# A change to a kernel

A Trainium2 kernel in raw Bass. Each change is traced through the code before it is run; then its result is given, and at the end why.

## The inputs

From the reference program:

~~~python
D_MODEL = 1024
BATCH = 1
SEQ = 1024
DEPTH = 1
N_MIXERS = 2
N_CONV_LAYERS = (DEPTH + N_MIXERS - 1) // N_MIXERS
N_ATTN_LAYERS = DEPTH // N_MIXERS
CONV_KERNEL = 31
CONV_EXPAND = 2
HEAD_DIM = 128
HEADS_PER_GROUP = D_MODEL // HEAD_DIM
DILATED_GROUPS = ((128, 1), (512, 4), (2048, 16))
N_GROUPS = len(DILATED_GROUPS)
N_TOTAL_HEADS = N_GROUPS * HEADS_PER_GROUP
GROUP_WIDTH = HEADS_PER_GROUP * HEAD_DIM
QKV_WIDTH = N_GROUPS * 3 * GROUP_WIDTH
BLOCK = 128
ALIBI_MAX = 8.0
D_FF = 2816
FFN_KERNEL = 3
EPS = 1e-6
kernel_name = "hybrid_conformer_dilated_attn_convffn"
_drawn_inputs = setup_inputs
def setup_inputs(seed: int = 0) -> dict:
    key = jax.random.key(seed)
    ks = jax.random.split(key, 24)
    f32 = jnp.float32
    nrm = lambda k, shape, scale: jax.random.normal(k, shape, f32) * scale
    D, Lc, La = D_MODEL, N_CONV_LAYERS, N_ATTN_LAYERS
    return {
        "x": jax.random.normal(ks[0], (BATCH, SEQ, D), f32),
        "norm_mix": 1.0 + nrm(ks[1], (DEPTH, D), 0.02),
        "norm_ffn": 1.0 + nrm(ks[2], (DEPTH, D), 0.02),
        "cm_w_in": nrm(ks[3], (Lc, D, CONV_EXPAND * D), D ** -0.5),
        "cm_b_in": nrm(ks[4], (Lc, CONV_EXPAND * D), 0.02),
        "cm_dw": nrm(ks[5], (Lc, CONV_KERNEL, D), CONV_KERNEL ** -0.5),
        "cm_dw_b": nrm(ks[6], (Lc, D), 0.02),
        "cm_ln_g": 1.0 + nrm(ks[7], (Lc, D), 0.02),
        "cm_ln_b": nrm(ks[8], (Lc, D), 0.02),
        "cm_w_out": nrm(ks[9], (Lc, D, D), D ** -0.5),
        "cm_b_out": nrm(ks[10], (Lc, D), 0.02),
        "at_w_qkv": nrm(ks[11], (La, D, QKV_WIDTH), D ** -0.5),
        "at_q_norm": 1.0 + nrm(ks[12], (La, N_TOTAL_HEADS, HEAD_DIM), 0.02),
        "at_k_norm": 1.0 + nrm(ks[13], (La, N_TOTAL_HEADS, HEAD_DIM), 0.02),
        "at_w_out": nrm(ks[14], (La, GROUP_WIDTH, D), GROUP_WIDTH ** -0.5),
        "ff_w_up": nrm(ks[15], (DEPTH, D, 2 * D_FF), D ** -0.5),
        "ff_dw": nrm(ks[16], (DEPTH, FFN_KERNEL, 2 * D_FF), FFN_KERNEL ** -0.5),
        "ff_dw_b": nrm(ks[17], (DEPTH, 2 * D_FF), 0.02),
        "ff_w_down": nrm(ks[18], (DEPTH, D_FF, D), D_FF ** -0.5),
    }
def setup_inputs(seed=0):
    import zlib
    import numpy as np
    out = dict(_drawn_inputs(seed))
    spreads = {}
    factors = {'norm_mix': 4.163,
     'norm_ffn': 4.129,
     'cm_b_in': 4.276,
     'cm_ln_g': 4.179,
     'cm_ln_b': 5.058,
     'cm_b_out': 3.004,
     'ff_dw_b': 4.381,
     'cm_dw_b': 5.21}
    for name, (base, spread) in spreads.items():
        noise = np.random.default_rng([zlib.crc32(name.encode()), seed]).standard_normal(out[name].shape)
        drawn = base * np.exp(spread * noise) if base else spread * noise
        out[name] = __import__('jax').numpy.asarray(drawn.astype(out[name].dtype))
    for name, factor in factors.items():
        out[name] = (out[name] * factor).astype(out[name].dtype)
    return out
~~~

## The kernel

This version passes the check below. Parts that the changes do not touch are left out, as marked.

~~~python
from contextlib import ExitStack
import concourse.bass as bass
from concourse import mybir
F32 = mybir.dt.float32
F32R = mybir.dt.float32r
ALU = mybir.AluOpType
ACT = mybir.ActivationFunctionType
P = 128
EPS = 1e-6
HI, LO = 0, 1
def conformer_ffn(nc, x, norm_mix, norm_ffn, w_in, b_in, dw, dw_b, ln_g, ln_b, w_out, b_out,
                  w_up, ff_dw, ff_dw_b, w_down, out):
    SEQ, D = x.shape
    KT = D // P
    HALF = 512
    NH = SEQ // HALF
    TH = HALF // P
    NT = SEQ // P
    TAPS = dw.shape[0]
    PAD = TAPS - 1
    FFK = ff_dw.shape[0]
    FF = w_down.shape[0]
    NP = FF // P
# ... lines 24 to 33 stand in the diff
    w_in_v = w_in.rearrange("(k p) n -> p k n", p=P)
    w_out_v = w_out.rearrange("(k p) n -> p k n", p=P)
    w_up_v = w_up.rearrange("(k p) n -> p k n", p=P)
    w_down_v = w_down.rearrange("(k p) n -> p k n", p=P)
    ctx = ExitStack()
    with ctx:
        def sb(name, shape, dt=F32):
            return ctx.enter_context(nc.sbuf_tensor(name, shape, dt))
        def sem(name):
            return ctx.enter_context(nc.semaphore(name))
        ITEM = KT * 2 * P
        W = PAD + HALF
        work_at = nc.sbuf_base + -nc.sbuf_base % 32
        work = sb("work", [P, 14336])
        hT = sb("hT", [P, NH, 2, KT, HALF], F32R)
        u_all = sb("u_all", [P, NH * KT * W])
        raw = sb("raw", [P, 2, ITEM])
        wsp = sb("wsp", [P, 2, 2, ITEM], F32R)
        cols = sb("cols", [P, 480])
# ... lines 53 to 59 stand in the diff
            size = 4
            for n in shape[1:]:
                size *= n
            assert byte + size <= 14336 * 4
            return nc.alloc_sbuf_tensor_at(name, shape, dt, offset=work_at + byte)
# ... lines 65 to 84 stand in the diff
            return raw[:, n % 2, :].rearrange("p (k g c) -> p k g c", k=KT, g=2)
        def wtile(slot, part, k, g):
            o = (k * 2 + g) * P
            return wsp[:, slot, part, o:o + P]
        C_DW, C_FF = 0, TAPS * KT
        C_NMIX = C_FF + (FFK + 1) * 2 * NP
        C_NFFN, C_BIN, C_DWB, C_LNG, C_LNB = (C_NMIX + KT * n for n in (1, 2, 4, 5, 6))
        NCOLS = C_LNB + KT
        assert NCOLS == 480
        def col(n):
            return cols[:, n:n + 1]
        ssq, rms, rrms, eps = small[:, 0:NT], small[:, 8:16], small[:, 16:24], small[:, 24:25]
        ps = ctx.enter_context(nc.psum_tensor("ps", [P, 8, HALF], F32))
        B_G, B_A, B_CONV, B_T, B_DOWN = 0, 2, 4, 4, 4
        B_MEAN, B_VAR = (6, 3), (7, 2)
        B_UPG, B_UPV, B_LOOP = 0, 1, 2
# ... lines 101 to 108 left out
        raw_hi, raw_lo = sem("raw_hi"), sem("raw_lo")
        squared, rms_ready, rrms_ready, diag_ready = (
            sem("squared"), sem("rms_ready"), sem("rrms_ready"), sem("diag_ready"))
        turned, h_hi, h_lo = sem("turned"), sem("h_hi"), sem("h_lo")
        g_done, a_done, sig_done, glu_done = sem("g_done"), sem("a_done"), sem("sig_done"), sem("glu_done")
        tap_done = [sem("tap_done0"), sem("tap_done1")]
        conv_joined, prod_ready, pool_tap = sem("conv_joined"), sem("prod_ready"), sem("pool_tap")
        mean_done, centred, sq_done, var_added, std_done, rstd_done, scaled = (
            sem("mean_done"), sem("centred"), sem("sq_done"), sem("var_added"), sem("std_done"),
            sem("rstd_done"), sem("scaled"))
        z_hi, z_full, z_lo = sem("z_hi"), sem("z_full"), sem("z_lo")
        out_read, out_done, x2_done = sem("out_read"), sem("out_done"), sem("x2_done")
        upg_done, upv_done, down_done, added = sem("upg_done"), sem("upv_done"), sem("down_done"), sem("added")
        g_first, g_second, g_taps, v_first, v_second, v_taps = (
# ... lines 123 to 131 stand in the diff
        F1 = last0 + 5
        I_FFN = (F0, F1)
        I_END = F1 + 2 + 3 * (NQ - 1)
        def item_ready(eng, n):
            eng.wait_ge(raw_loaded[n % 2], (n // 2 + 1) * 32)
        unit_at, taps_at, n_joined = {}, [0, 0], 0
        for units in CHAINS:
            if len(units) == 2:
                for i in range(2):
                    taps_at[i] += TAPS
                    unit_at[units[i]] = (tap_done[i], taps_at[i])
            else:
                taps_at = [taps_at[0] + (TAPS + 1) // 2, taps_at[1] + TAPS // 2]
                n_joined += 1
# ... lines 146 to 156 stand in the diff
            def load_pair(par, w, c, gap):
                for g in range(2):
                    sp.dma_start(raw_pair(par)[:, :, g, :], w[:, :, bass.ds(c + g * gap, P)]).then_inc(
                        raw_loaded[par % 2], 16)
            def load_in(par, c):
                sp.dma_start(raw_pair(par)[:, :, 0, :], w_in_v[:, :, bass.ds(c * P + D, P)]).then_inc(raw_loaded[par % 2], 16)
                sp.dma_start(raw_pair(par)[:, :, 1, :], w_in_v[:, :, bass.ds(c * P, P)]).then_inc(raw_loaded[par % 2], 16)
# ... lines 164 to 173 left out
            def raw_free(n):
                sp.wait_ge(raw_lo, n - 1)
            for t in range(TH):
                sp.dma_start(x_in[:, t, :], x_v[t]).then_inc(x_loaded[t], 16)
            load_in(0, 0)
            for t in range(TH, NT):
                sp.dma_start(x_in[:, t, :], x_v[t]).then_inc(x_loaded[t], 16)
            load_in(1, 1)
            with sp.Fori(0, (KT - 2) // 2) as i:
# ... lines 183 to 188 stand in the diff
                             b_out[:, c * 512:(c + 1) * 512]).then_inc(raw_loaded[I_BOUT % 2], 16)
# ... lines 190 to 198 stand in the diff
                    raw_free(F + p)
                    load_pair(F + p, w_up_v, p * P, FF)
                if h == 1:
                    sp.wait_ge(added, NQ * TH)
                    for t in range(TH):
                        sp.dma_start(out_v[t], x2[0][:, t, :]).then_inc(stored, 16)
# ... lines 205 to 231 left out
        def _(pool):
# ... lines 233 to 239 left out
            nc.gpsimd.memset(u[0][:, :, 0:PAD], 0.0).then_inc(pad_ready, 1)
            def split_lo(n, lo, src, hi):
                pool.wait_ge(raw_hi, n + 1)
                nc.gpsimd.tensor_tensor(lo, src, hi.bitcast(F32), ALU.subtract).then_inc(raw_lo, 1)
            def split_slot(n, par, slot):
# ... lines 245 to 296 stand in the diff
        @block.scalar
        def _(a):
# ... lines 299 to 315 left out
            def split_hi(n, dst, src=None):
                item_ready(a, n)
                src = raw[:, n % 2, :] if src is None else src
                nc.scalar.activation(dst, src, ACT.Copy).then_inc(raw_hi, 1)
            def square(n_before, t, src, junk, waits):
                for w, value in waits:
                    a.wait_ge(w, value)
                if n_before:
                    a.wait_ge(squared, n_before)
                nc.scalar.activation(junk, src, ACT.Square, accum_out=ssq[:, t:t + 1]).then_inc(squared, 1)
# ... lines 326 to 329 left out
            def turned_hi(stage, slot, gain):
                for k in range(KT):
                    n = stage * KT + k
                    a.wait_ge(turned, n + 1)
                    nc.scalar.activation(hT[:, slot, HI, k, :], ps[:, B_T + n % 4, :], ACT.Copy,
                                         scale=col(gain + k)).then_inc(h_hi, 1)
# ... lines 336 to 340 left out
            split_hi(0, wsp[:, 0, HI, :])
            a.wait_ge(cols_ready, 1)
            turned_hi(0, 0, C_NMIX)
# ... lines 344 to 349 stand in the diff
                    a.wait_ge(g_done, c * NH + h + 1)
                    if c:
                        a.wait_ge(glu_done, (c - 1) * NH + 1 + h)
                    nc.scalar.activation(sig[:, h, :], ps[:, B_G + h, :], ACT.Sigmoid,
                                         bias=col(C_BIN + KT + c)).then_inc(sig_done, 1)
            product_at = [0]
            def products(count):
                for i in range(product_at[0], product_at[0] + count):
                    n, j = divmod(i, TAPS)
                    c, h = POOL_UNITS[n]
                    if j == 0:
                        a.wait_ge(glu_done, NH * c + h + 1)
                    if j >= RING:
                        a.wait_ge(pool_tap, n * (TAPS - 1) + max(j - RING, 1))
                    elif n:
                        a.wait_ge(pool_tap, n * (TAPS - 1))
                    src, w = u[h][:, c, j:j + HALF], col(C_DW + j * KT + c)
                    if j == 0:
                        ins = nc.scalar.activation(ring[:, 0, :], src, ACT.Identity, scale=w, bias=col(C_DWB + c))
                    else:
# ... lines 370 to 399 stand in the diff
                                         bias=col(C_LNB + k)).then_inc(signal, 1)
# ... lines 401 to 431 stand in the diff
                                                        (1, B_UPV, upv_done, y_v, v_first, act_lo)):
                    a.wait_ge(done, n + 1)
# ... lines 434 to 456 left out
            def group(h, q, s, i=0, work=(), last=False):
                n = I_FFN[h] + 2 + 3 * s
                pair(h, q * 2, 0, (s + 1) % 2, down_next=item(n + 2, i))
                if work:
                    work[0]()
                pair(h, q * 2 + 1, 1, (s + 1) % 2, other_next=item(n + 3, i),
                     own_next=None if last else item(n + 4, i))
                if work:
                    work[1]()
            def first_pairs(h):
                pair(h, 0, 0, 0)
# ... lines 468 to 485 stand in the diff
            first_pairs(1)
            with a.Fori(0, (NQ - 3) // 2) as i:
# ... lines 488 to 492 left out
        def _(dve):
            v = nc.vector
            def diagonals(stage, h, waits):
                dve.wait_ge(rms_ready, stage + 1)
                v.reciprocal(rrms[:, h * TH:(h + 1) * TH], rms[:, h * TH:(h + 1) * TH]).then_inc(rrms_ready, 1)
                for w, value in waits:
# ... lines 499 to 505 stand in the diff
                for k in range(KT):
                    n = stage * KT + k
                    dve.wait_ge(h_hi, n + 1)
# ... lines 509 to 525 stand in the diff
                units = CHAINS[n]
                if len(units) == 2:
                    chains = [(unit, range(TAPS)) for unit in units]
                else:
                    chains = [(units[0], range(0, TAPS, 2)), (units[0], range(1, TAPS, 2))]
                for step in range(len(chains[0][1])):
                    for i, ((c, h), taps) in enumerate(chains):
                        if step >= len(taps):
                            continue
                        j = taps[step]
# ... lines 536 to 542 stand in the diff
                        src, w = u[h][:, c, j:j + HALF], col(C_DW + j * KT + c)
                        if j == 0:
                            ins = v.tensor_scalar(acc, src, w, col(C_DWB + c), ALU.mult, ALU.add)
# ... lines 546 to 556 stand in the diff
                        taps_done[i] += 1
                    for work in (hooks or {}).get(step, ()):
# ... lines 559 to 567 stand in the diff
                for c in conv_order[h]:
                    v.tensor_tensor(u[h][:, c, PAD:], u[h][:, c, PAD:], ps[:, B_MEAN[h], :],
# ... lines 570 to 583 stand in the diff
                dve.wait_ge(out_done, h * DH * TH + i + 1)
                dve.wait_ge(x_again[h], 16)
                x2_t = x2[h][:, t, d * 512:(d + 1) * 512]
                v.tensor_tensor(x2_t, x2_t, ps[:, t, :], ALU.add).then_inc(x2_done, 1)
            dve.wait_ge(cols_turned, 1)
            v.tensor_copy(cols[:, :], ps[:, 0, 0:NCOLS]).then_inc(cols_ready, 1)
            dve.wait_ge(ident_ready, 1)
            diagonals(0, 0, [(cols_ready, 1)])
            turned_lo(0, 0, C_NMIX)
            diagonals(1, 1, [(turned, KT)])
# ... lines 594 to 615 stand in the diff
                w1 = cols[:, bass.ds(f + (C_FF + 2 * NP), 1)]
                w0 = cols[:, bass.ds(f + C_FF, 1)]
                dve.wait_ge(first, n + 1)
                def tap(dst, src, w):
                    return v.scalar_tensor_tensor(out=dst, in0=src, scalar=w, in1=dst, op0=ALU.mult, op1=ALU.add)
# ... lines 621 to 650 left out
            def group(h, q, s, conv_taps=lambda n: None, between=lambda: None):
                pair(h, q * 2, 0, (s + 1) % 2, conv_taps=conv_taps)
                between()
                pair(h, q * 2 + 1, 1, (s + 1) % 2, down_of=q + (h * NQ - 1), conv_taps=conv_taps)
            ffn_input(0)
            pair(0, 0, 0, 0)
            pair(0, 1, 1, 0)
            with dve.Fori(0, NI) as i:
# ... lines 659 to 675 stand in the diff
            centre(1)
            group(0, NQ - 2, 2 * NI, between=lambda: scale(1))
# ... lines 678 to 692 left out
        def _(pe):
            mm = nc.tensor.matmul
            PASSES = ((HI, HI), (HI, LO), (LO, HI))
            def turn(stage, src):
                pe.wait_ge(diag_ready, stage + 1)
                for k in range(KT):
                    n = stage * KT + k
                    if n >= 4:
# ... lines 701 to 707 stand in the diff
                    if each is not None:
                        pe.wait_ge(h_lo, each + k + 1)
                    for n, (pw, px) in enumerate(PASSES):
# ... lines 711 to 722 stand in the diff
            for r, k in enumerate((P, TAPS * KT - P, 4 * NP, 4 * NP, 7 * KT)):
                ins = nc.tensor.transpose(ps[:, 0, at:at + k], rows[0:k, r, :], ident[0:k, 0:k])
                at += k
# ... lines 726 to 741 stand in the diff
                    pe.wait_ge(s, value)
                    ins = mm(ps[:, B_MEAN[h], :], ones[:, :], u[h][:, c, PAD:], start=(n == 0), stop=(n == KT - 1))
                ins.then_inc(mean_done, 1)
# ... lines 745 to 751 stand in the diff
                    d, kh = divmod(i, 2)
                    pe.wait_ge(raw_lo, n + 1)
# ... lines 754 to 765 stand in the diff
                        if kh:
                            for part in (HI, LO):
                                ins = mm(ps[:, t, :], one_row[:, :], b_row[:, part, d * 512:(d + 1) * 512],
# ... lines 769 to 775 stand in the diff
                    if t >= t_free:
                        pe.wait_ge(added, n * TH + (t - 1))
                    for b in range(DH):
# ... lines 779 to 783 left out
                    ins.then_inc(down_done, 1)
            def in_wd(part, o):
                return wd[:, part, o:o + 512]
            def up_pair(n, item_, slot):
# ... lines 788 to 794 stand in the diff
                pe.wait_ge(raw_lo, item_ + 3)
                down(q + (h * NQ - 1), s % 2, in_wd)
            def first_pairs(h):
# ... lines 798 to 805 stand in the diff
                for s in range(2):
                    group(0, i * 2 + (s + 1), i * 6 + (F0 + 2 + 3 * s), s)
# ... lines 808 to 840 left out
~~~

## The check

Each version is built for the chip and then run in the instruction-level simulator with its race detector on. The run must end, and the outputs must be finite and agree with the reference within bounds. A version can fail by a data race, a semaphore race, a deadlock, NaN or inf, wrong values, a read of memory that it has not written, or a refusal by the build. The simulator fills memory that was never written with NaN and refuses most reads of bytes that still belong to an earlier tile. The race detector takes semaphore waits and drains, with what follows from them, as order. Queue order serves between TensorE's matmuls and transposes, except in the row-tile case below; on another engine it does not order a compute instruction's write after an earlier compute instruction's read, whatever the distance. It also counts as data races, when nothing orders them, two engines on one PSUM bank and 32-partition quadrant, reads included; two matmuls from different row tiles of one tiling mode into one bank and quadrant; and two Pool instructions in which different Q7 cores both read or both write the same 16 partitions, the cores being counted from each operand's start partition. A wait on an engine's compute instruction covers its earlier compute instructions. Most reads of SBUF or PSUM bytes last written under another tensor's name are refused, padding included.

## Change 1, to the kernel above

~~~diff
--- before.py
+++ after.py
@@ -24,10 +24,12 @@
     NQ = NP // 2
     DH = D // 512
     assert NH == 2 and KT == 8 and DH == 2 and FFK == 3 and NP == 22
-    CHAINS = [((0, 0), (0, 1)), ((1, 0), (1, 1)), ((3, 0), (4, 0)), ((6, 0),), ((7, 0),), ((3, 1),)]
-    POOL_UNITS = [(2, 0), (5, 0), (2, 1)]
+    CHAINS = [((0, 0),), ((2, 0),), ((3, 0), (5, 0)), ((6, 0), (7, 0)), ((0, 1), (1, 1))]
+    POOL_UNITS = [(1, 0), (4, 0), (2, 1), (3, 1)]
     LOOP_FIRST = 4
-    RING = 4
+    RING = 3
+    TAPS_BEFORE, TAPS_A_TURN = 3, 6
+    assert TAPS_BEFORE % RING == 0 and TAPS_A_TURN % RING == 0
     NI = (NQ - 3) // 2
     x_v = x.rearrange("(t p) d -> t p d", p=P)
     out_v = out.rearrange("(t p) d -> t p d", p=P)
@@ -53,7 +55,7 @@
         ident = sb("ident", [P, P])
         ones = sb("ones", [P, P])
         one_row = sb("one_row", [1, P], F32R)
-        diag_acc = sb("diag_acc", [P, HALF])
+        acc_sum = sb("acc_sum", [P, HALF])
         small = sb("small", [P, 32])
         tails = sb("tails", [P, 2 * NP * (FFK - 1)])
         def over(byte, name, shape, dt=F32):
@@ -65,20 +67,18 @@
         x_in = over(0, "x_in", [P, NT, D])
         rows = over(32768, "rows", [P, 5, P])
         sig = over(53248, "sig", [P, NH, HALF])
-        odd_sum = over(32768, "odd_sum", [P, HALF])
+        diag = over(32768, "diag", [P, HALF])
         act = over(0, "act", [P, 2, 2, 2, HALF], F32R)
         wd = over(16384, "wd", [P, 2, ITEM], F32R)
         y_g = over(32768, "y_g", [P, HALF])
         y_v = over(34816, "y_v", [P, HALF])
-        sq = over(36864, "sq", [P, 2, HALF])
-        std = over(40960, "std", [P, HALF])
-        rstd = over(43008, "rstd", [P, HALF])
         ring = over(36864, "ring", [P, RING, HALF])
+        norm = [over(at, f"norm{h}", [P, 4, HALF]) for h, at in enumerate((0, 36864))]
         b_row = over(45056, "b_row", [1, 2, D], F32R)
         u = [u_all[:, h * KT * W:(h + 1) * KT * W].rearrange("p (k s) -> p k s", k=KT) for h in range(NH)]
         x2 = [u_all[:, h * KT * W:h * KT * W + TH * D].rearrange("p (t d) -> p t d", t=TH) for h in range(NH)]
         sig_flat = sig[:, :, :].rearrange("p h s -> p (h s)")
-        sq_flat = sq[:, :, :].rearrange("p h s -> p (h s)")
+        junk = [norm[h][:, 0:2, :].rearrange("p n s -> p (n s)") for h in range(NH)]
         def banks(b):
             return ps[:, b:b + 2, :].rearrange("p b s -> p (b s)")
         def raw_pair(n):
@@ -123,9 +123,10 @@
             sem("g_first"), sem("g_second"), sem("g_taps"), sem("v_first"), sem("v_second"), sem("v_taps"))
         silu_done, prod_done, act_hi, act_lo = (
             sem("silu_done"), sem("prod_done"), sem("act_hi"), sem("act_lo"))
-        I_BOUT = KT
+        I_BOUT = 2 * KT - 1
         I_OUT = (tuple(range(I_BOUT + 1, I_BOUT + 5)), )
-        F0 = I_BOUT + 5
+        I_IN_LAST = I_BOUT + 5
+        F0 = I_IN_LAST + 1
         last0 = F0 + 2 + 3 * (NQ - 1)
         I_OUT += ((last0, last0 + 1, last0 + 3, last0 + 4), )
         I_DOWN_LAST = last0 + 2
@@ -146,11 +147,16 @@
                 unit_at[units[0]] = (conv_joined, n_joined)
         for n, unit in enumerate(POOL_UNITS):
             unit_at[unit] = (pool_tap, (TAPS - 1) * (n + 1))
+        LOOP_TAPS, LOOP_JOINED = tuple(taps_at), n_joined
         for n in range(NI):
-            unit_at[(LOOP_FIRST + n, 1)] = (tap_done[0], taps_at[0] + TAPS * (n + 1))
+            unit_at[(LOOP_FIRST + n, 1)] = (conv_joined, n_joined + n + 1)
         assert len(unit_at) == KT * NH
-        LOOP_TAPS = taps_at[0]
-        conv_order = [(0, 1, 3, 4, 2, 5, 6, 7), tuple(range(KT))]
+        conv_order = [(0, 1, 2, 3, 5, 6, 7, 4), (0, 1, 2, 4, 5, 6, 7, 3)]
+        A_UNIT = TAPS - 1
+        def tap_cut(n):
+            return min(max(5 * (n - 2), 0), 2 * TAPS - 2)
+        def out_slot(h, i):
+            return (i + 1 - h) % 2
         block = ctx.enter_context(nc.Block())
         @block.sync
         def _(sp):
@@ -183,6 +189,12 @@
                 for j in range(2):
                     raw_free(i * 2 + (2 + j))
                     load_in(j, i * 2 + (2 + j))
+            with sp.Fori(0, (KT - 2) // 2) as i:
+                for j in range(2):
+                    raw_free(i * 2 + (KT + j))
+                    load_in(j, i * 2 + j)
+            raw_free(2 * KT - 2)
+            load_in(2 * KT - 2, KT - 2)
             raw_free(I_BOUT)
             for c in range(2):
                 sp.dma_start(raw[0:1, I_BOUT % 2, c * 512:(c + 1) * 512],
@@ -190,9 +202,11 @@
             for i, n in enumerate(I_OUT[0]):
                 raw_free(n)
                 load_out(n, i)
-                if i == 1:
+                if i == 2:
                     sp.wait_ge(z_lo, KT)
                     sp.dma_start(x2[0], x_v[0:TH].rearrange("t p d -> p t d")).then_inc(x_again[0], 16)
+            raw_free(I_IN_LAST)
+            load_in(I_IN_LAST, KT - 1)
             def ffn_loads(h):
                 F = I_FFN[h]
                 for p in range(2):
@@ -245,52 +259,60 @@
                 split_lo(n, wsp[:, slot, LO, :], raw[:, par % 2, :], wsp[:, slot, HI, :])
             def split_down(n, par):
                 split_lo(n, wd[:, LO, :], raw[:, par % 2, :], wd[:, HI, :])
+            def tap(unit, j, turn=0):
+                c, h = POOL_UNITS[unit]
+                pool.wait_ge(prod_ready, turn * TAPS_A_TURN + (unit * TAPS + j + 1))
+                if unit or j > 1:
+                    pool.wait_ge(pool_tap, turn * TAPS_A_TURN + (unit * A_UNIT + j - 1))
+                before = ring[:, 0, :] if j == 1 else acc_sum[:, :]
+                dst = u[h][:, c, PAD:] if j == TAPS - 1 else acc_sum[:, :]
+                nc.gpsimd.tensor_tensor(dst, before, ring[:, j % RING, :], ALU.add).then_inc(pool_tap, 1)
             def taps(unit, first, last):
-                c, h = POOL_UNITS[unit]
                 for j in range(max(first, 1), last):
-                    pool.wait_ge(prod_ready, unit * TAPS + j + 1)
-                    done = unit * (TAPS - 1) + j - 1
-                    if done:
-                        pool.wait_ge(pool_tap, done)
-                    before = ring[:, 0, :] if j == 1 else diag_acc[:, :]
-                    dst = u[h][:, c, PAD:] if j == TAPS - 1 else diag_acc[:, :]
-                    nc.gpsimd.tensor_tensor(dst, before, ring[:, j % RING, :], ALU.add).then_inc(pool_tap, 1)
-            for n in range(4):
+                    tap(unit, j)
+            for n in range(2 * KT - 1):
                 split_slot(n, n, n % 2)
-            pool.wait_ge(turned, 2 * KT)
-            taps(0, 0, 10)
-            split_slot(4, 4, 0)
-            taps(0, 10, 22)
-            split_slot(5, 5, 1)
-            taps(0, 22, TAPS)
-            split_slot(6, 6, 0)
-            taps(1, 0, 10)
-            split_slot(7, 7, 1)
+                for i in range(tap_cut(n - 1), tap_cut(n)):
+                    if i % TAPS:
+                        tap(i // TAPS, i % TAPS)
+            taps(1, tap_cut(2 * KT - 2) - TAPS, TAPS)
             split_lo(I_BOUT, b_row[:, LO, :], raw[0:1, I_BOUT % 2, 0:D], b_row[:, HI, :])
-            taps(1, 10, TAPS)
-            for i in range(2):
-                split_slot(I_OUT[0][i], I_OUT[0][i], i)
+            split_slot(I_OUT[0][0], I_OUT[0][0], out_slot(0, 0))
+            split_slot(I_OUT[0][1], I_OUT[0][1], out_slot(0, 1))
             taps(2, 0, 6)
-            split_slot(I_OUT[0][2], I_OUT[0][2], 0)
-            taps(2, 6, 12)
-            split_slot(I_OUT[0][3], I_OUT[0][3], 1)
-            taps(2, 12, 24)
+            split_slot(I_OUT[0][2], I_OUT[0][2], out_slot(0, 2))
+            taps(2, 6, 11)
+            split_slot(I_OUT[0][3], I_OUT[0][3], out_slot(0, 3))
+            taps(2, 11, 16)
+            split_slot(I_IN_LAST, I_IN_LAST, 1)
+            taps(2, 16, 22)
             split_slot(F0, F0, 0)
-            taps(2, 24, TAPS)
+            taps(2, 22, TAPS)
+            taps(3, 0, TAPS_BEFORE)
             def ffn_splits(h):
                 F = I_FFN[h]
                 split_slot(F + 1, F + 1, 1)
-                with pool.Fori(0, (NQ - 1) // 2) as i:
+                turns = NI if h == 0 else (NQ - 1) // 2
+                with pool.Fori(0, turns) as i:
                     for s in range(2):
                         n = F + 2 + 3 * s
                         split_slot(i * 6 + n, n, 0)
                         split_slot(i * 6 + (n + 1), n + 1, 1)
                         split_down(i * 6 + (n + 2), n + 2)
+                        if h == 0:
+                            for j in range(TAPS_A_TURN // 2):
+                                tap(3, TAPS_BEFORE + s * (TAPS_A_TURN // 2) + j, i)
             ffn_splits(0)
+            for j in range(TAPS_BEFORE + NI * TAPS_A_TURN, TAPS):
+                tap(3, j)
+            for n in range(F0 + 2 + 6 * NI, last0, 3):
+                split_slot(n, n, 0)
+                split_slot(n + 1, n + 1, 1)
+                split_down(n + 2, n + 2)
             for i in range(4):
                 if i == 2:
                     split_down(I_DOWN_LAST, I_DOWN_LAST)
-                split_slot(I_OUT[1][i], I_OUT[1][i], i % 2)
+                split_slot(I_OUT[1][i], I_OUT[1][i], out_slot(1, i))
             split_slot(F1, F1, 0)
             ffn_splits(1)
             split_slot(I_END, I_END, 0)
@@ -344,6 +366,7 @@
             for t in range(TH, NT):
                 square(t, t, x_in[:, t, :], sig_flat, [(x_loaded[t], 16)])
             root(1, NT)
+            split_hi(1, wsp[:, 1, HI, :])
             turned_hi(1, 1, C_NMIX)
             def sigmoids(c):
                 for h in range(NH):
@@ -370,30 +393,54 @@
                         ins = nc.scalar.activation(ring[:, j % RING, :], src, ACT.Copy, scale=w)
                     ins.then_inc(prod_ready, 1)
                 product_at[0] += count
-            split_hi(1, wsp[:, 1, HI, :])
+            def sigmoid(n):
+                a.wait_ge(g_done, n + 1)
+                if n >= 2:
+                    a.wait_ge(glu_done, n - 1)
+                nc.scalar.activation(sig[:, n % 2, :], ps[:, B_G + n % 2, :], ACT.Sigmoid,
+                                     bias=col(C_BIN + KT + n % KT)).then_inc(sig_done, 1)
+            def product(unit, j, turn=0):
+                c, h = POOL_UNITS[unit]
+                if j == 0:
+                    a.wait_ge(glu_done, h * KT + c + 1)
+                if j >= RING:
+                    a.wait_ge(pool_tap, turn * TAPS_A_TURN + (unit * A_UNIT + max(j - RING, 1)))
+                elif unit:
+                    a.wait_ge(pool_tap, unit * A_UNIT)
+                if j == 0:
+                    ins = nc.scalar.activation(ring[:, 0, :], u[h][:, c, 0:HALF], ACT.Identity,
+                                               scale=col(C_DW + c), bias=col(C_DWB + c))
+                else:
+                    src = u_all[:, bass.ds(turn * TAPS_A_TURN + ((h * KT + c) * W + j), HALF)]
+                    w = cols[:, bass.ds(turn * (TAPS_A_TURN * KT) + (C_DW + j * KT + c), 1)]
+                    ins = nc.scalar.activation(ring[:, j % RING, :], src, ACT.Copy, scale=w)
+                ins.then_inc(prod_ready, 1)
+            product_at = [0]
+            def products(count):
+                for i in range(product_at[0], product_at[0] + count):
+                    product(i // TAPS, i % TAPS)
+                product_at[0] += count
             a.wait_ge(squared, NT)
-            for c in range(KT):
-                if c and c + 1 < KT:
-                    a.wait_ge(a_done, c * NH)
-                    split_hi(c + 1, wsp[:, (c + 1) % 2, HI, :])
-                sigmoids(c)
-                if c == KT - 2:
-                    split_hi(I_BOUT, b_row[:, HI, :], raw[0:1, I_BOUT % 2, 0:D])
-                products({2: 13, 3: 12, 4: 6, 5: 13, 6: 13, 7: 5}.get(c, 0))
-            a.wait_ge(a_done, KT * NH)
-            for i in range(2):
-                split_hi(I_OUT[0][i], wsp[:, i, HI, :])
+            for n in range(2 * KT - 2):
+                if n:
+                    a.wait_ge(a_done, n)
+                    split_hi(n + 1, wsp[:, (n + 1) % 2, HI, :])
+                sigmoid(n)
+                if tap_cut(n + 1):
+                    products(tap_cut(n + 1) + 1 - product_at[0])
+            products(2 * TAPS - product_at[0])
+            split_hi(I_BOUT, b_row[:, HI, :], raw[0:1, I_BOUT % 2, 0:D])
+            a.wait_ge(a_done, 2 * KT - 2)
+            split_hi(I_OUT[0][0], wsp[:, out_slot(0, 0), HI, :])
             def layernorm_stats(h):
                 for k in range(KT):
                     n = h * KT + k
                     a.wait_ge(centred, n + 1)
-                    if n >= 2:
+                    if k >= 2:
                         a.wait_ge(var_added, n - 1)
-                    nc.scalar.activation(sq[:, n % 2, :], u[h][:, conv_order[h][k], PAD:], ACT.Square).then_inc(sq_done, 1)
+                    nc.scalar.activation(norm[h][:, k % 2, :], u[h][:, conv_order[h][k], PAD:], ACT.Square).then_inc(sq_done, 1)
                 a.wait_ge(var_added, (h + 1) * KT)
-                if h:
-                    a.wait_ge(rstd_done, h)
-                nc.scalar.activation(std[:, :], ps[:, B_VAR[h], :], ACT.Sqrt, bias=eps).then_inc(std_done, 1)
+                nc.scalar.activation(norm[h][:, 2, :], ps[:, B_VAR[h], :], ACT.Sqrt, bias=eps).then_inc(std_done, 1)
             def silus(h, k0, k1):
                 def silu(k, dst, signal):
                     nc.scalar.activation(dst, u[h][:, k, PAD:], ACT.Silu, scale=col(C_LNG + k),
@@ -401,31 +448,38 @@
                 for k in range(k0, k1 + 1):
                     if k < k1:
                         a.wait_ge(scaled, h * KT + k + 1)
-                        silu(k, hT[:, 1, HI, k, :], z_hi)
+                        silu(k, hT[:, 0, HI, k, :], z_hi)
                     if k > k0:
                         a.wait_ge(z_hi, h * KT + k)
                         silu(k - 1, u[h][:, k - 1, PAD:], z_full)
-            a.wait_ge(pool_tap, 2 * (TAPS - 1))
             layernorm_stats(0)
-            silus(0, 0, KT)
-            a.wait_ge(rstd_done, 1)
-            products(8)
+            sigmoid(2 * KT - 2)
+            silus(0, 0, KT // 2)
+            a.wait_ge(a_done, 2 * KT - 1)
+            split_hi(I_OUT[0][1], wsp[:, out_slot(0, 1), HI, :])
+            silus(0, KT // 2, KT)
+            products(7)
             a.wait_ge(out_read, 1)
-            split_hi(I_OUT[0][2], wsp[:, 0, HI, :])
-            products(6)
+            split_hi(I_OUT[0][2], wsp[:, out_slot(0, 2), HI, :])
+            products(5)
             a.wait_ge(out_done, TH)
-            split_hi(I_OUT[0][3], wsp[:, 1, HI, :])
-            products(12)
+            split_hi(I_OUT[0][3], wsp[:, out_slot(0, 3), HI, :])
+            products(5)
             a.wait_ge(out_read, 2)
-            split_hi(F0, wsp[:, 0, HI, :])
-            products(TAPS - 26)
+            split_hi(I_IN_LAST, wsp[:, 1, HI, :])
             def ffn_input(h):
                 for t in range(TH):
-                    square(NT + h * TH + t, h * TH + t, x2[h][:, t, :], sq_flat,
-                           [(x2_done, (h * DH + 1) * TH + t + 1), (pool_tap, 3 * (TAPS - 1)), (var_added, (h + 1) * KT)])
+                    square(NT + h * TH + t, h * TH + t, x2[h][:, t, :], junk[h], [(x2_done, (h * DH + 1) * TH + t + 1)])
                 root(h, NT + (h + 1) * TH)
+                if h == 0:
+                    split_hi(I_FFN[h], wsp[:, 0, HI, :])
+                    sigmoid(2 * KT - 1)
+                    products(5)
+                    a.wait_ge(a_done, 2 * KT)
                 split_hi(I_FFN[h] + 1, wsp[:, 1, HI, :])
-                turned_hi(2 + h, 0, C_NFFN)
+                turned_hi(2 + h, 1, C_NFFN)
+                if h == 0:
+                    products(3 * TAPS + TAPS_BEFORE - product_at[0])
             def pair(h, p, par, slot, down_next=None, other_next=None, own_next=None):
                 n = p + h * NP
                 for g, bank, done, dst, first, free in ((0, B_UPG, upg_done, y_g, g_first, prod_done),
@@ -468,18 +522,23 @@
                 pair(h, 1, 1, 0, other_next=item(I_FFN[h] + 2), own_next=item(I_FFN[h] + 3))
             ffn_input(0)
             first_pairs(0)
+            def tap_products(s, i):
+                for j in range(TAPS_A_TURN // 2):
+                    product(3, TAPS_BEFORE + s * (TAPS_A_TURN // 2) + j, i)
             with a.Fori(0, NI) as i:
                 for s in range(2):
-                    group(0, i * 2 + (s + 1), s, i)
+                    group(0, i * 2 + (s + 1), s, i, (lambda: None, lambda: tap_products(s, i)))
+            for j in range(TAPS_BEFORE + NI * TAPS_A_TURN, TAPS):
+                product(3, j)
             layernorm_stats(1)
             group(0, NQ - 2, 2 * NI, 0, (lambda: silus(1, 0, 4), lambda: silus(1, 4, KT)))
             group(0, NQ - 1, 2 * NI + 1)
             a.wait_ge(down_done, (NQ - 1) * TH)
             split_hi(I_DOWN_LAST, wd[:, HI, :])
             a.wait_ge(out_read, 3)
-            split_hi(I_OUT[1][2], wsp[:, 0, HI, :])
+            split_hi(I_OUT[1][2], wsp[:, out_slot(1, 2), HI, :])
             a.wait_ge(out_done, 3 * TH)
-            split_hi(I_OUT[1][3], wsp[:, 1, HI, :])
+            split_hi(I_OUT[1][3], wsp[:, out_slot(1, 3), HI, :])
             a.wait_ge(out_read, 4)
             split_hi(F1, wsp[:, 0, HI, :])
             ffn_input(1)
@@ -499,7 +558,7 @@
                     dve.wait_ge(w, value)
                 dve.wait_ge(rrms_ready, stage + 1)
                 for t in range(TH):
-                    ins = v.tensor_scalar(diag_acc[:, t * P:(t + 1) * P], ident[:, :],
+                    ins = v.tensor_scalar(diag[:, t * P:(t + 1) * P], ident[:, :],
                                           rrms[:, h * TH + t:h * TH + t + 1], None, ALU.mult)
                 ins.then_inc(diag_ready, 1)
             def turned_lo(stage, slot, gain):
@@ -509,17 +568,17 @@
                     v.scalar_tensor_tensor(out=hT[:, slot, LO, k, :], in0=ps[:, B_T + n % 4, :], scalar=col(gain + k),
                                            in1=hT[:, slot, HI, k, :].bitcast(F32), op0=ALU.mult,
                                            op1=ALU.subtract).then_inc(h_lo, 1)
-            def glu(c):
-                for h in range(NH):
-                    dve.wait_ge(sig_done, c * NH + h + 1)
-                    dve.wait_ge(a_done, c * NH + h + 1)
-                    spots = [(u[h][:, c, PAD:], 0)]
-                    if h == 0:
-                        spots.insert(0, (u[1][:, c, 0:PAD], HALF - PAD))
-                    for dst, s in spots:
-                        ins = v.scalar_tensor_tensor(out=dst, in0=ps[:, B_A + h, s:], scalar=col(C_BIN + c),
-                                                     in1=sig[:, h, s:], op0=ALU.add, op1=ALU.mult)
-                    ins.then_inc(glu_done, 1)
+            def glu(n):
+                h, c = divmod(n, KT)
+                dve.wait_ge(sig_done, n + 1)
+                dve.wait_ge(a_done, n + 1)
+                spots = [(u[h][:, c, PAD:], 0)]
+                if h == 0:
+                    spots.insert(0, (u[1][:, c, 0:PAD], HALF - PAD))
+                for dst, s in spots:
+                    ins = v.scalar_tensor_tensor(out=dst, in0=ps[:, B_A + n % 2, s:], scalar=col(C_BIN + c),
+                                                 in1=sig[:, n % 2, s:], op0=ALU.add, op1=ALU.mult)
+                ins.then_inc(glu_done, 1)
             taps_done = [0, 0]
             joined = [0]
             def conv(n, hooks=None):
@@ -536,7 +595,7 @@
                         if taps_done[i]:
                             dve.wait_ge(tap_done[i], taps_done[i])
                         if step == 0:
-                            dve.wait_ge(glu_done, c * NH + h + 1)
+                            dve.wait_ge(glu_done, h * KT + c + 1)
                         if step == 0 and joined[0]:
                             dve.wait_ge(conv_joined, joined[0])
                         acc = ps[:, B_CONV + i, :]
@@ -546,11 +605,9 @@
                         elif step == 0:
                             ins = v.tensor_scalar(acc, src, w, None, ALU.mult)
                         else:
-                            dst = acc
-                            if len(units) == 2 and j == TAPS - 1:
-                                dst = src
-                            elif len(units) == 1 and j == TAPS - 2:
-                                dst = odd_sum[:, :]
+                            dst = src if j == TAPS - 1 else acc
+                            if j == TAPS - 1 and len(units) == 1:
+                                dve.wait_ge(tap_done[1], taps_done[1])
                             ins = v.scalar_tensor_tensor(out=dst, in0=src, scalar=w, in1=acc,
                                                          op0=ALU.mult, op1=ALU.add)
                         ins.then_inc(tap_done[i], 1)
@@ -559,9 +616,9 @@
                         work()
                 if len(units) == 1:
                     c, h = units[0]
-                    for i in range(2):
-                        dve.wait_ge(tap_done[i], taps_done[i])
-                    v.tensor_tensor(u[h][:, c, PAD:], ps[:, B_CONV, :], odd_sum[:, :], ALU.add).then_inc(conv_joined, 1)
+                    dve.wait_ge(tap_done[0], taps_done[0])
+                    v.tensor_tensor(u[h][:, c, PAD:], u[h][:, c, PAD:], ps[:, B_CONV + 1, :],
+                                    ALU.add).then_inc(conv_joined, 1)
                     joined[0] += 1
             def centre(h):
                 dve.wait_ge(mean_done, h + 1)
@@ -570,14 +627,14 @@
                                     ALU.subtract).then_inc(centred, 1)
             def scale(h):
                 dve.wait_ge(std_done, h + 1)
-                v.reciprocal(rstd[:, :], std[:, :]).then_inc(rstd_done, 1)
+                v.reciprocal(norm[h][:, 3, :], norm[h][:, 2, :]).then_inc(rstd_done, 1)
                 dve.wait_ge(rstd_done, h + 1)
                 for k in range(KT):
-                    v.tensor_tensor(u[h][:, k, PAD:], u[h][:, k, PAD:], rstd[:, :], ALU.mult).then_inc(scaled, 1)
+                    v.tensor_tensor(u[h][:, k, PAD:], u[h][:, k, PAD:], norm[h][:, 3, :], ALU.mult).then_inc(scaled, 1)
             def z_low(h, k0, k1):
                 for k in range(k0, k1):
                     dve.wait_ge(z_full, h * KT + k + 1)
-                    v.tensor_tensor(hT[:, 1, LO, k, :], u[h][:, k, PAD:], hT[:, 1, HI, k, :].bitcast(F32),
+                    v.tensor_tensor(hT[:, 0, LO, k, :], u[h][:, k, PAD:], hT[:, 0, HI, k, :].bitcast(F32),
                                     ALU.subtract).then_inc(z_lo, 1)
             def add_out(h, i):
                 d, t = divmod(i, TH)
@@ -594,22 +651,26 @@
             turned_lo(1, 1, C_NMIX)
             glu(0)
             dve.wait_ge(pad_ready, 1)
-            conv(0, {15: [lambda: glu(1)]})
-            glu(2)
-            conv(1, {14: [lambda: glu(3)], 29: [lambda: glu(4)]})
-            conv(2, {13: [lambda: glu(5)], 27: [lambda: glu(6)]})
-            conv(3)
-            glu(7)
-            conv(4)
+            def at(first, every, works):
+                return {first + every * i: [w] for i, w in enumerate(works)}
+            def glus(a, b):
+                return [lambda n=n: glu(n) for n in range(a, b)]
+            conv(0, at(7, 8, glus(1, 3)))
+            conv(1, at(6, 8, glus(3, 5)))
+            conv(2, at(6, 8, glus(5, 9)))
+            conv(3, at(5, 8, glus(9, 13)))
+            glu(2 * KT - 3)
             centre(0)
             scale(0)
+            glu(2 * KT - 2)
             z_low(0, 0, KT)
-            conv(5, {14: [lambda: add_out(0, 0)]})
-            for n in range(1, DH * TH):
-                add_out(0, n)
+            adds = [lambda n=n: add_out(0, n) for n in range(DH * TH)]
+            conv(4, {**at(8, 2, adds[:TH]), **at(23, 2, adds[TH:])})
             def ffn_input(h):
-                diagonals(2 + h, h, [(pool_tap, (TAPS - 1) * len(POOL_UNITS)), (turned, (2 + h) * KT)])
-                turned_lo(2 + h, 0, C_NFFN)
+                diagonals(2 + h, h, [(turned, (2 + h) * KT)])
+                if h == 0:
+                    glu(2 * KT - 1)
+                turned_lo(2 + h, 1, C_NFFN)
             def later_taps(h, p, g, bank, y, first, second, done):
                 n = p + h * NP
                 f = p + g * NP
@@ -659,17 +720,28 @@
                 next_tap = [0]
                 def conv_taps(count):
                     for j in range(next_tap[0], min(next_tap[0] + count, TAPS)):
-                        dve.wait_ge(tap_done[0], i * TAPS + (LOOP_TAPS + j))
-                        acc = ps[:, B_LOOP, :]
+                        e = j % 2
+                        per_turn = (TAPS + 1 - e) // 2
+                        dve.wait_ge(tap_done[e], i * per_turn + (LOOP_TAPS[e] + j // 2))
+                        if j < 2:
+                            dve.wait_ge(conv_joined, i + LOOP_JOINED)
+                        acc = ps[:, B_LOOP + e, :]
                         src = u_all[:, bass.ds(i * W + ((KT + LOOP_FIRST) * W + j), HALF)]
                         w = cols[:, bass.ds(i + (C_DW + j * KT + LOOP_FIRST), 1)]
                         if j == 0:
                             ins = v.tensor_scalar(acc, src, w, cols[:, bass.ds(i + (C_DWB + LOOP_FIRST), 1)],
                                                   ALU.mult, ALU.add)
+                        elif j == 1:
+                            ins = v.tensor_scalar(acc, src, w, None, ALU.mult)
                         else:
+                            if j == TAPS - 1:
+                                dve.wait_ge(tap_done[1], i * (TAPS // 2) + (LOOP_TAPS[1] + TAPS // 2))
                             ins = v.scalar_tensor_tensor(out=src if j == TAPS - 1 else acc, in0=src, scalar=w,
                                                          in1=acc, op0=ALU.mult, op1=ALU.add)
-                        ins.then_inc(tap_done[0], 1)
+                        ins.then_inc(tap_done[e], 1)
+                        if j == TAPS - 1:
+                            dve.wait_ge(tap_done[0], i * per_turn + (LOOP_TAPS[0] + per_turn))
+                            v.tensor_tensor(src, src, ps[:, B_LOOP + 1, :], ALU.add).then_inc(conv_joined, 1)
                     next_tap[0] += count
                 for s in range(2):
                     group(0, i * 2 + (s + 1), s, conv_taps)
@@ -701,7 +773,7 @@
                         pe.wait_ge(h_lo, n - 3)
                     for t in range(TH):
                         ins = mm(ps[:, B_T + n % 4, t * P:(t + 1) * P], src[:, t, k * P:(k + 1) * P],
-                                 diag_acc[:, t * P:(t + 1) * P], start=True, stop=True)
+                                 diag[:, t * P:(t + 1) * P], start=True, stop=True)
                     ins.then_inc(turned, 1)
             def project(bank, slot, g, x_slot, signal, each=None):
                 for k in range(KT):
@@ -711,12 +783,14 @@
                         ins = mm(ps[:, bank, :], wtile(slot, pw, k, g), hT[:, x_slot, px, k, :],
                                  start=(k == 0 and n == 0), stop=(k == KT - 1 and n == 2))
                 ins.then_inc(signal, 1)
-            def in_pair(c, slot):
-                pe.wait_ge(raw_lo, c + 1)
-                for bank, g, free, signal in ((B_G, 0, sig_done, g_done), (B_A, 1, glu_done, a_done)):
-                    for h in range(NH):
-                        pe.wait_ge(free, (c - 1) * NH + h + 1)
-                        project(bank + h, slot, g, h, signal)
+            def in_pair(n, par, h, item_=None, after=None):
+                pe.wait_ge(raw_lo, (n if item_ is None else item_) + 1)
+                for i, (bank, g, free, signal) in enumerate(((B_G, 0, sig_done, g_done), (B_A, 1, glu_done, a_done))):
+                    if after is None:
+                        pe.wait_ge(free, n - 1)
+                    else:
+                        pe.wait_ge(*after[i])
+                    project(bank + par, par, g, h, signal)
             pe.wait_ge(ident_ready, 1)
             pe.wait_ge(rows_loaded, 11 * 16)
             at = 0
@@ -726,16 +800,18 @@
             assert at == NCOLS
             ins.then_inc(cols_turned, 1)
             pe.wait_ge(ones_ready, 3)
-            for h in range(NH):
-                turn(h, x_in[:, h * TH:(h + 1) * TH, :])
+            for n in range(2):
+                turn(n, x_in[:, n * TH:(n + 1) * TH, :])
                 pe.wait_ge(cols_ready, 1)
-                pe.wait_ge(raw_lo, 1)
-                project(B_G + h, 0, 0, h, g_done, each=h * KT)
-                project(B_A + h, 0, 1, h, a_done)
-            with pe.Fori(1, KT - 1, 2) as c:
-                in_pair(c, 1)
-                in_pair(c + 1, 0)
-            in_pair(KT - 1, 1)
+                pe.wait_ge(raw_lo, n + 1)
+                project(B_G + n, n, 0, 0, g_done, each=n * KT)
+                project(B_A + n, n, 1, 0, a_done)
+            with pe.Fori(2, KT, 2) as n:
+                in_pair(n, 0, 0)
+                in_pair(n + 1, 1, 0)
+            with pe.Fori(KT, 2 * KT - 2, 2) as n:
+                in_pair(n, 0, 1)
+                in_pair(n + 1, 1, 1)
             def statistics(h):
                 for n, c in enumerate(conv_order[h]):
                     s, value = unit_at[(c, h)]
@@ -745,7 +821,7 @@
                 for k in range(KT):
                     n = h * KT + k
                     pe.wait_ge(sq_done, n + 1)
-                    mm(ps[:, B_VAR[h], :], ones[:, :], sq[:, n % 2, :], start=(k == 0),
+                    mm(ps[:, B_VAR[h], :], ones[:, :], norm[h][:, k % 2, :], start=(k == 0),
                        stop=(k == KT - 1)).then_inc(var_added, 1)
             def project_out(h):
                 for i, n in enumerate(I_OUT[h]):
@@ -754,12 +830,14 @@
                     for t in range(TH):
                         if d and not kh:
                             pe.wait_ge(x2_done, h * DH * TH + t + 1)
+                        elif h == 0 and not kh:
+                            pe.wait_ge((sig_done, glu_done)[t // 2], 2 * KT - 1 - t % 2)
                         if t == 0 and d == 0:
                             pe.wait_ge(z_lo, h * KT + (kh + 1) * KT // 2)
                         for k in range(KT // 2):
                             for m, (pz, pw) in enumerate(PASSES):
-                                ins = mm(ps[:, t, :], hT[:, 1, pz, kh * KT // 2 + k, t * P:(t + 1) * P],
-                                         wsp[:, i % 2, pw, k * 512:(k + 1) * 512],
+                                ins = mm(ps[:, t, :], hT[:, 0, pz, kh * KT // 2 + k, t * P:(t + 1) * P],
+                                         wsp[:, out_slot(h, i), pw, k * 512:(k + 1) * 512],
                                          start=(not kh and k == 0 and m == 0), stop=False)
                         if t == TH - 1 and not kh:
                             ins.then_inc(out_read, 1)
@@ -769,7 +847,9 @@
                                          start=False, stop=(part == LO))
                             ins.then_inc(out_done, 1)
             statistics(0)
+            in_pair(2 * KT - 2, 0, 1)
             project_out(0)
+            in_pair(2 * KT - 1, 1, 1, I_IN_LAST, ((x2_done, DH * TH - 2), (x2_done, DH * TH)))
             def down(n, slot, weights, t_free=2):
                 pe.wait_ge(act_lo, n * 2 + 2)
                 for t in range(TH):
@@ -788,7 +868,7 @@
                 pe.wait_ge(raw_lo, item_ + 1)
                 for bank, g, free, signal in ((B_UPG, 0, g_taps, upg_done), (B_UPV, 1, v_taps, upv_done)):
                     pe.wait_ge(free, n)
-                    project(bank, slot, g, 0, signal)
+                    project(bank, slot, g, 1, signal)
             def group(h, q, item_, s):
                 up_pair(q * 2 + h * NP, item_, 0)
                 up_pair(q * 2 + (h * NP + 1), item_ + 1, 1)
@@ -798,8 +878,8 @@
                 turn(2 + h, x2[h])
                 pe.wait_ge(x2_done, (h + 1) * DH * TH)
                 pe.wait_ge(raw_lo, I_FFN[h] + 1)
-                project(B_UPG, 0, 0, 0, upg_done, each=(2 + h) * KT)
-                project(B_UPV, 0, 1, 0, upv_done)
+                project(B_UPG, 0, 0, 1, upg_done, each=(2 + h) * KT)
+                project(B_UPV, 0, 1, 1, upv_done)
                 up_pair(h * NP + 1, I_FFN[h] + 1, 1)
             first_pairs(0)
             with pe.Fori(0, NI) as i:
~~~

### Trace

1. Hunks in order.
 - CHAINS, POOL_UNITS, RING (4 to 3) and tap constants are redistributed.
 - `diag_acc` becomes `acc_sum` plus `diag` over byte 32768; `odd_sum`, `sq`, `std`, `rstd` go; `norm[0]` sits at byte 0 and `norm[1]` at 36864.
 - Items are renumbered: `I_BOUT` 15, `I_OUT[0]` 16..19, `I_IN_LAST` 20, `F0` 21.
 - `unit_at` for loop units moves to `conv_joined`; `conv_order` changes; `out_slot` is new.
 - Sync reloads w_in for half 1.
 - Pool taps are respread, and unit (3,1) enters the FFN loop.
 - Scalar gets per-half sigmoids, per-tap products and z in hT slot 0.
 - DVE gets per-half glu, the in-place last tap, and loop taps split over `B_LOOP` and `B_LOOP + 1`.
 - PE gets per-half `in_pair`, two late `in_pair` calls, and hT slots swapped.

2. Byte map. `norm[0]` covers 0..8191, over `x_in` and later `act`. `norm[1]` covers 36864..45055, ending where `b_row` starts. `ring` is 36864..43007. `diag` is 32768..34815, over `rows`.
 Could DVE overwrite `rows` while PE transposes it? `dve.wait_ge(cols_turned, 1)` precedes `diagonals(0, ...)`.
 Could `norm[1]` overwrite `ring` too early? Its first square waits `centred`, behind `mean_done`, behind `pool_tap` for (3,1). Each norm plane is written under its own name before it is read. Closed.

3. Items. Sync loads 0, 1, then 2..7, then 8..13 with columns 0..5, then 14 with column 6, then b_out as 15. Parity and `raw_free(n)` (`raw_lo` at least n-1) agree. `out_slot(0, i)` gives 1, 0, 1, 0; item 20 uses slot 1 and F0 slot 0.
 Is slot 1 free for item 20? `a.wait_ge(out_read, 2)` comes after the third output item, its previous user. Slot 0 for F0 follows the squares, which wait `x2_done`; that stands behind `out_done`. Slot 1 for F0+1 waits `a_done` 16.

4. Does the late order deadlock? PE runs statistics(0), `in_pair(14)`, project_out(0), `in_pair(15)`. `in_pair(14)` needs `raw_lo` 15, and `sig_done` and `glu_done` 13, all available before DVE's `centre(0)`. Scalar runs `sigmoid(14)` after its statistics; DVE issues `glu(14)` after `scale(0)` and before `z_low`. Item 17's high split waits `a_done` 15, which needs none of the later z work. Sync holds item 19 for `z_lo` 8, which needs only items through 17. No cycle appears.

5. PSUM in project_out(0): banks 0..3 wait `(sig_done, glu_done)[t // 2]` at 15 or 14, so the readers of banks 0 and 2 (pair 14) and 1 and 3 (pair 13) are finished. `in_pair(15)` writes bank 1 after `x2_done` 6 and bank 3 after 8, the two reads of those banks. These waits match.

6. Pool and Scalar ring. Unit 2 products reach 7, 12, 17 at the splits of items 18 to 20 and 22 after F0's high split, while Pool taps before the matching low splits end at 5, 10, 15, 21. Product j waits the tap of j-3; j=21 needs tap 18, inside `taps(2, 16, 22)`. Unit 3 makes 3 products before the loop, 24 in four trips, and 4 after. In trip 1 real j=9 waits local tap 7, slightly strict, but products through 8 already exist. Closed.

7. Single-unit conv: j=30 writes u in place after `dve.wait_ge(tap_done[1], taps_done[1])`, and the chain wait covers tap 28. The join waits tap 30 and adds bank 5. The next chain's step 0 waits `conv_joined`. Ordered.

8. FFN loop conv: `acc = ps[:, B_LOOP + e, :]` with `B_LOOP` 2, so odd taps use bank 3, and the join reads `ps[:, B_LOOP + 1, :]`, bank 3 again. Earlier only bank 2 was used. Who else owns bank 3? `B_MEAN, B_VAR = (6, 3), (7, 2)`: half 1's mean is in bank 3. These constants are unchanged.

9. Is half 1's first mean matmul ordered after the last loop join? `conv_order[1]` is (0, 1, 2, 4, 5, 6, 7, 3). The n=0 matmul waits only `unit_at[(0, 1)]`, a `tap_done[0]` count reached in conv(4) before the loop; n=1 waits `tap_done[1]` and n=2 waits `pool_tap` 90, both also met before the loop. Only n=3..6 wait `conv_joined`. With `start=(n == 0)`, the first matmul overwrites bank 3.

10. Could PE's position supply the missing order? In the last trip q=8, so `up_pair` 17 waits `g_taps` and `v_taps` 17, covering pairs through 16, and `down(7)` concerns pairs 14 and 15. DVE can still have the end of pair 17 of that trip, with its last `conv_taps` call and the join, before `centre(1)`. Thirty-one taps are spread by `next_tap` over four pairs; the exact counts and PE's lines after the loop are left out. Scalar and DVE both place half 1's statistics straight after the loop, which puts PE's `statistics(1)` there too. The printed waits do not hold it behind (7,1)'s join.

11. Consequence: PE writes bank 3, all quadrants, while DVE may write odd taps there or read it in the join. The Trainium skill's PSUM page says two engines on one bank and quadrant at once raise a collision, whatever the columns. An overwrite would also spoil the odd partial sum. Bank 2 is safe: variance matmuls follow `centred`, hence the whole mean.

12. Ranking. Slot, ring, item and work-area suspicions close. The bank 3 sharing between the split loop chain and `B_MEAN[1]` stays open, with no printed wait between the last join and the first mean matmul. An unordered PSUM access should be reported before wrong values are compared. The reservation is a possible wait among the omitted PE lines.

Verdict before the run: it fails with a data race (chance of passing: 23 in 100).

### Result

The version deadlocked.

~~~text
DeadlockException: Deadlock detected!
simulate(): machine quiescent with 46 timeline(s) still parked — deadlock:
  core 0 I-1063: parked on SemWait { wait: SyncWait { sync_type: semaphore, id: 132, ant_name: Some("glu_done"), wait_mode: sem_ge_imm, wait_value: Some(6), wait_reg: None }, receive_overhead_ns: 8 }
  core 0 I-2369: parked on SemWait { wait: SyncWait { sync_type: semaphore, id: 132, ant_name: Some("glu_done"), wait_mode: sem_ge_imm, wait_value: Some(6), wait_reg: None }, receive_overhead_ns: 11 }
  core 0 I-4449: parked on SemWait { wait: SyncWait { sync_type: semaphore, id: 132, ant_name: Some("glu_done"), wait_mode: sem_ge_reg, wait_value: None, wait_reg: Some("PE_PE___fori_4360_i_snap_4363") }, receive_overhead_ns: 29 }
[cut]
~~~

## Trying a fix

The printed timelines all wait for `glu_done` 6; the third names a PE register, the other engines are not named, and the message is cut. Only `glu(5)` gives the sixth count. `conv(0)` issues `glu(1)` and `glu(2)`, `conv(1)` issues 3 and 4, so five are done when `conv(2)` starts. Its chain ((3, 0), (5, 0)) waits at step 0 for 0 * KT + 5 + 1 = 6, but the hook holding `glu(5)` runs at step 6: DVE waits for itself. Scalar's `sigmoid(7)` and PE's `in_pair(7)` also need 6. The new CHAINS with `glus(5, 9)` set it off. `glu(5)` must precede `conv(2)`; `conv(1)` has hook steps 0..15. No other chain repeats this slip. Behind it, step 9's bank 3 gap needs the last join awaited first.

~~~diff
--- before.py
+++ after.py
@@ -152,5 +152,5 @@
             unit_at[(LOOP_FIRST + n, 1)] = (conv_joined, n_joined + n + 1)
         assert len(unit_at) == KT * NH
-        conv_order = [(0, 1, 2, 3, 5, 6, 7, 4), (0, 1, 2, 4, 5, 6, 7, 3)]
+        conv_order = [(0, 1, 2, 3, 5, 6, 7, 4), (7, 0, 1, 2, 4, 5, 6, 3)]
         A_UNIT = TAPS - 1
         def tap_cut(n):
@@ -657,6 +657,6 @@
                 return [lambda n=n: glu(n) for n in range(a, b)]
             conv(0, at(7, 8, glus(1, 3)))
-            conv(1, at(6, 8, glus(3, 5)))
-            conv(2, at(6, 8, glus(5, 9)))
+            conv(1, at(5, 5, glus(3, 6)))
+            conv(2, at(6, 8, glus(6, 9)))
             conv(3, at(5, 8, glus(9, 13)))
             glu(2 * KT - 3)
~~~

`glu(5)` now runs at step 15 of `conv(1)`. It needs pair 5, which needs only `glu_done` 4, given by `glu(3)` at step 5, so no new cycle forms. `conv(2)` keeps three hooks. Half 1's first mean matmul now waits `conv_joined` 6, after the last use of bank 3 by the loop; PE already had to reach that count in the same sum. The main risk is another fault in the long part not yet run, including left-out lines. Chance of passing: 72 in 100.

The patched version passed the check.

The run confirms that the hang is gone; it was not run on a chip. The early `glu(5)` cures it. Putting (7,1) first was not tested alone: it closes step 9's gap, but the place where PE calls `statistics(1)` stands in left-out lines. "all wait for `glu_done` 6" is too wide: PE's line prints no value. "needs only `glu_done` 4" is false: `in_pair(5)` also waits `raw_lo` 6 and `sig_done` 4.

## Why change 1 failed

An engine cannot be freed from a wait by an increment that stands later in its own queue. That rests on the code's order and on VectorE's strict FIFO in the Trainium skill's PSUM page. Before the change `((3, 0), (4, 0))` asked for at most 9 and `glu(0)` to `glu(4)` had given 10. A chip would hang too: the skill's page on debugging hangs names unsatisfiable semaphore waits as a cause.

The trace in hindsight. Step 1 only said that `CHAINS` was redistributed, and no step compared each chain's first wait with the glu hooks. Step 4 searched for deadlock only in the late part and ended "No cycle appears"; step 7 treated only single-unit chains. Step 4's "all available before DVE's `centre(0)`" was false: DVE stops at step 0 of `conv(2)`, so `glu_done` stays at 5 and never reaches 13. That each chain's inputs were ready was assumed, although all the lines needed are printed and belong to one queue.

The bank 3 concern of steps 8 to 11 is a separate matter, not reached by the failing run. Its arithmetic stands: in the failing version the first mean matmul of half 1 has no wait of its own on the loop. The patched version puts (7,1) first in `conv_order[1]`, so that matmul waits for the last `conv_joined`. Whether the race would have been reported without that line was not run. Step 12 erred in ranking it first, since the certain hang comes earlier.

To carry over. When units move between chains whose producers are hooked into the same engine's queue, count the increments issued before each chain's first wait and compare them with the largest value that any of its units asks for.
